# A change to a kernel

A Trainium2 kernel in raw Bass. Each change is traced through the code before it is run; then its result is given, and at the end why.

## The inputs

From the reference program:

~~~python
D_MODEL = 1024
BATCH = 1
SEQ = 256
DEPTH = 2
PLE_DIM = 256
FOX_HEADS = 8
FOX_HEAD_DIM = 64
FOX_WIDTH = FOX_HEADS * FOX_HEAD_DIM
Q_BLOCK = 128
POOL_WINDOWS = (2, 4, 8, 16)
POOL_GROUPS = 4
POOL_GROUP_DIM = 128
POOL_WIDTH = POOL_GROUPS * POOL_GROUP_DIM
GDN_HEADS = 4
GDN_HEAD_DIM = 128
GDN_WIDTH = GDN_HEADS * GDN_HEAD_DIM
GDN_CONV = 4
GDN_CHUNK = 64
N_BRANCHES = 3
IN_SPLITS = (3 * FOX_WIDTH, FOX_HEADS, POOL_WIDTH, 3 * GDN_WIDTH, GDN_HEADS, GDN_HEADS, GDN_WIDTH, N_BRANCHES * D_MODEL)
IN_WIDTH = sum(IN_SPLITS)
PEER_HEADS = 8
PEER_KEYS = 128
PEER_N_EXPERTS = PEER_KEYS * PEER_KEYS
PEER_QUERY_DIM = 256
PEER_HALF = PEER_QUERY_DIM // 2
PEER_TOPK = 16
PEER_TOKEN_BLOCK = 128
DEEPNORM_ALPHA = (2 * DEPTH) ** 0.25
DEEPNORM_BETA = (8 * DEPTH) ** -0.25
LN_EPS = 1e-5
RMS_EPS = 1e-6
L2_EPS = 1e-6
kernel_name = "hybrid_fox_pool_gdn_peer_deepnorm"
_drawn_inputs = setup_inputs
def setup_inputs(seed: int = 0) -> dict:
    key = jax.random.key(seed)
    ks = jax.random.split(key, 26)
    f32 = jnp.float32
    nrm = lambda k, shape, s: jax.random.normal(k, shape, f32) * s
    dt = jnp.exp(jax.random.uniform(ks[9], (DEPTH, GDN_HEADS), f32, math.log(1e-3), math.log(1e-1)))
    return {
        "x": nrm(ks[0], (BATCH, SEQ, D_MODEL), 1.0),
        "p": nrm(ks[1], (DEPTH, BATCH, SEQ, PLE_DIM), 1.0),
        "w_in": nrm(ks[2], (DEPTH, D_MODEL, IN_WIDTH), D_MODEL ** -0.5),
        "fox_fb": 3.0 + nrm(ks[3], (DEPTH, FOX_HEADS), 0.5),
        "pool_w": nrm(ks[4], (DEPTH, POOL_GROUPS, POOL_GROUP_DIM, POOL_GROUP_DIM), POOL_GROUP_DIM ** -0.5),
        "pool_scale": 1.0 + nrm(ks[5], (DEPTH, POOL_WIDTH), 0.1),
        "gdn_conv": nrm(ks[6], (DEPTH, GDN_CONV, 1, 3 * GDN_WIDTH), GDN_CONV ** -0.5),
        "gdn_a_log": jnp.log(jax.random.uniform(ks[7], (DEPTH, GDN_HEADS), f32, 1.0, 16.0)),
        "gdn_dt_bias": dt + jnp.log(-jnp.expm1(-dt)),
        "gdn_norm": 1.0 + nrm(ks[8], (DEPTH, GDN_HEAD_DIM), 0.05),
        "w_branch": nrm(ks[10], (DEPTH, N_BRANCHES, FOX_WIDTH, D_MODEL), FOX_WIDTH ** -0.5),
        "w_out": nrm(ks[11], (DEPTH, D_MODEL, D_MODEL), D_MODEL ** -0.5 * DEEPNORM_BETA),
        "ln1_g": 1.0 + nrm(ks[12], (DEPTH, D_MODEL), 0.05),
        "ln1_b": nrm(ks[13], (DEPTH, D_MODEL), 0.02),
        "peer_wq": nrm(ks[14], (DEPTH, D_MODEL, PEER_HEADS * PEER_QUERY_DIM), D_MODEL ** -0.5),
        "peer_k1": nrm(ks[15], (DEPTH, PEER_HEADS, PEER_KEYS, PEER_HALF), PEER_HALF ** -0.5),
        "peer_k2": nrm(ks[16], (DEPTH, PEER_HEADS, PEER_KEYS, PEER_HALF), PEER_HALF ** -0.5),
        "peer_u": nrm(ks[17], (DEPTH, PEER_N_EXPERTS, D_MODEL), D_MODEL ** -0.5),
        "peer_v": nrm(ks[18], (DEPTH, PEER_N_EXPERTS, D_MODEL), DEEPNORM_BETA),
        "ple_gate": nrm(ks[19], (DEPTH, D_MODEL, D_MODEL), D_MODEL ** -0.5),
        "ple_proj": nrm(ks[20], (DEPTH, PLE_DIM, D_MODEL), PLE_DIM ** -0.5 * DEEPNORM_BETA),
        "ln2_g": 1.0 + nrm(ks[21], (DEPTH, D_MODEL), 0.05),
        "ln2_b": nrm(ks[22], (DEPTH, D_MODEL), 0.02),
    }
def setup_inputs(seed=0):
    import zlib
    import numpy as np
    out = dict(_drawn_inputs(seed))
    spreads = {}
    factors = {}
    for name, (base, spread) in spreads.items():
        noise = np.random.default_rng([zlib.crc32(name.encode()), seed]).standard_normal(out[name].shape)
        drawn = base * np.exp(spread * noise) if base else spread * noise
        out[name] = __import__('jax').numpy.asarray(drawn.astype(out[name].dtype))
    for name, factor in factors.items():
        out[name] = (out[name] * factor).astype(out[name].dtype)
    return out
~~~

## The kernel

This version passes the check below. Parts that the changes do not touch are left out, as marked.

~~~python
import itertools
from contextlib import ExitStack
import numpy as np
import concourse.bass as bass
from concourse import mybir
F32 = mybir.dt.float32
F32R = mybir.dt.float32r
U32 = mybir.dt.uint32
ALU = mybir.AluOpType
ACT = mybir.ActivationFunctionType
AX_X = mybir.AxisListType.X
P = 128
D = 1024
KT = D // P
T = 256
NB = T // P
DEPTH = 2
PLE = 256
FH, FD = 8, 64
GH, GD = 4, 128
CHUNK = 64
# ... lines 22 to 29 left out
LEVELS = 6
# ... lines 31 to 38 left out
C_CID = C_DMASK + CHUNK
# ... lines 40 to 49 left out
NPARAM = Q_PT + 2 * T
# ... lines 51 to 56 left out
def steps():
    s = [("hT", b, q) for b in range(2) for q in range(2)]
    s += [("smallT",), ("pool", 0), ("pool", 1), ("small", 0), ("small", 1), ("softplus",)]
    s += [("gdn", 0, 0), ("gdn", 0, 1), ("cum", 0), ("cum", 1), ("cumT",)]
    s += [("gdn", 1, 0), ("gdn", 1, 1), ("gbc", 0), ("gbc", 1)]
    s += [("gdn", 2, 0), ("gdn", 2, 1), ("pooled", 0), ("pooled", 1), ("fq", 0), ("fq", 1), ("poolmix", 0), ("poolmix", 1)]
    s += [("tr", 0, 0), ("tr", 1, 0), ("tr", 2, 0), ("fk", 0), ("fk", 1)]
    s += [("t4", k, 0) for k in range(4)]
    s += [("tr", 0, 1), ("tr", 1, 1), ("tr", 2, 1), ("fv", 0), ("fv", 1)]
    s += [("t4", k, 1) for k in range(4)]
    s += [("lt", 0), ("at", 0), ("lt", 1), ("at", 1), ("wide", 0, 0, 0), ("wide", 0, 0, 1), ("t0", 0), ("t0", 1), ("wide", 0, 1, 0)]
    def fs(b, hp):
        return [("fs", b, hp, j) for j in range(2)]
    def gate(n):
        return [[("gate", n, c, b) for b in range(2)] for c in range(2)]
    def br(n):
        return [[("br", n, c, b) for b in range(2)] for c in range(2)]
    halves = [("wide", i, j, b) for i in range(3) for j in range(4) for b in range(2)][3:]
    def gated(n):
        out = []
        for step in [halves.pop(0) for _ in range(n)]:
            out += [step] + ([("wide_out", step[1], step[3])] if step[2] == 3 and step[1] < 2 else [])
        return out
    def attend(k):
        out = [("shares", *divmod(k - 1, 4))] if 1 <= k < 9 else []
        out += [("fo", *divmod(k - 3, 4))] if k >= 3 else []
        out += [("pt", *divmod(k - 2, 4))] if 2 <= k < 10 else []
        return out + (fs(*divmod(k, 4)) if k < 8 else [])
# ... lines 85 to 92 stand in the diff
        s += [("vn", b, c)] + exponentials(5 + n) + gated(1) + [("o", b, c)]
        s += [("dS", b, c)] + attend(6 + n) + (gated(1) if n < 2 else attend(9)) if n < 3 else attend(10)
    assert not halves
    s += [("late",), ("wide_out", 2, 0), ("wide_out", 2, 1), ("onorm", 0), ("onorm", 1)]
    for group in gate(1) + br(0) + br(1) + [gate(2)[0], [("oT", 0), ("oT", 1)], gate(2)[1]]:
        s += group
    s += br(2)[0] + [("br", 2, 1, 0), ("mT", 0, 0), ("mT", 1, 0), ("br", 2, 1, 1), ("mT", 0, 1)]
# ... lines 100 to 123 left out
    for step in STEPS[first:]:
        if step[0] in kinds:
# ... lines 126 to 134 left out
def first_products(L):
    turns = [[("hT", b, q) for q in range(2)] for b in range(2)]
    def products(b, js):
# ... lines 138 to 149 left out
NBANK = 6
def group_list():
    g = []
    for kind in ("pool", "gdn0", "gdn1", "gdn2", "fq", "fk", "fv"):
        if kind in ("fq", "fk"):
            g.append(([(kind, 0), (kind, 1)], True, [None, (kind, 0), None, (kind, 1)]))
        elif kind[:3] == "gdn":
            st = [("gdn", int(kind[3]), p) for p in range(2)]
# ... lines 158 to 161 left out
    for kind, n in (("gate", 1), ("br", 0), ("br", 1), ("gate", 2), ("br", 2)):
# ... lines 163 to 167 left out
    for hd in range(EH):
        if hd:
            made = ("wq", hd // 2, hd % 2)
# ... lines 171 to 179 left out
GROUPS = group_list()
# ... lines 181 to 190 left out
def dense_splits(lo):
    order = [i for i, g in enumerate(GROUPS) if g[1]]
    at = {}
    for a, b in zip(order, order[1:]):
        st = GROUPS[a][0]
# ... lines 196 to 203 left out
        for j, step in enumerate(steps):
# ... lines 205 to 208 left out
def build(nc, x, weights, params, lnrows, consts, experts, cum_rows, out):
    with ExitStack() as ctx:
# ... lines 211 to 241 left out
        fv = at(3072, 1024).rearrange("p (b n) -> p b n", b=2)
# ... lines 243 to 249 left out
        lt, att, Um = (at(7168 + 512 * i, 512).rearrange("p (b n) -> p b n", b=2) for i in range(3))
# ... lines 251 to 254 left out
        Ym, Xm = (fT[:, :, i, 0:GH * CHUNK] for i in (2, 3))
        Tm = fT[:, :, 2, GH * CHUNK:]
        kbe = at(15372, 1024).rearrange("p (b n) -> p b n", b=2)
# ... lines 258 to 303 left out
        psum = ctx.enter_context(nc.psum_tensor("psum", [P, NBANK, 512], F32))
# ... lines 305 to 310 left out
        after = cst[:, C_AFTER:C_AFTER + P]
# ... lines 312 to 314 left out
        cident = cst[:, C_CID:C_CID + CHUNK]
        def lev(i):
# ... lines 317 to 333 left out
        bank_filled = [sem(f"bank_filled{i}") for i in range(NBANK)]
        bank_drained = [sem(f"bank_drained{i}") for i in range(NBANK)]
# ... lines 336 to 339 left out
        u_init, x1_ready, x_ready = (sem(n) for n in ("u_init", "x1_ready", "x_ready"))
# ... lines 341 to 356 left out
        def place(L, step):
            n = L * len(FILLS) + FILLS.index(step)
            return n % NBANK, n // NBANK
        def bank(L, step):
            return psum[:, place(L, step)[0], :]
        def filled(L, step):
            b, use = place(L, step)
            return bank_filled[b], use + 1
        def drained(L, step):
            b, use = place(L, step)
            return bank_drained[b], use + 1
        def dense_consts(L):
# ... lines 369 to 374 stand in the diff
            n = L * len(RING_PIECES) + RING_PIECES.index(piece)
            return piece_in[n % RAWS], 16 * (n // RAWS + 1)
        def extra_home(L, piece):
            e, j = EXTRAS.index(piece), piece[1]
            if e < HIS:
                return hi_all[:, hi_slot(L, e) * PIECE:][:, 0:PIECE]
            if piece in KEY_PIECES:
                return hidden[:, KT * T + j * PIECE:][:, 0:PIECE]
# ... lines 383 to 437 left out
        def _(sp):
# ... lines 439 to 464 left out
            sp.dma_start(out[P:T, 0:512], h[:, 1, 0:512]).then_inc(out_sent, 16)
            sp.wait_ge(h2_ready, DEPTH * NB)
            sp.dma_start(out[P:T, 512:D], h[:, 1, 512:D]).then_inc(out_sent, 16)
            sp.wait_ge(out_sent, 16 * 3)
        @block.gpsimd
        def _(pool):
# ... lines 471 to 473 left out
            for L in range(DEPTH):
                for step in STEPS:
# ... lines 476 to 484 left out
                    if step == ("gbc", 1):
                        pool.wait_ge(cum_out, 16 * (L + 1))
                        if L:
                            pool.wait_ge(h2_ready, NB * L)
                        every = cum_rows[L].unsqueeze(0)
                        pool.dma_start(cdiag, every[:, :, 0:P].broadcast_to([P, FH, P])).then_inc(cdiag_in, 16)
                        pool.dma_start(ckeys, every.broadcast_to([P, FH, T])).then_inc(ckeys_in, 16)
                        pool.wait_ge(cdiag_in, 16 * (L + 1))
                        nc.gpsimd.tensor_tensor(cdiag, cdiag, each(cmask, FH), ALU.add).then_inc(cmask_added, 1)
                        pool.wait_ge(ckeys_in, 16 * (L + 1))
# ... lines 495 to 502 stand in the diff
                        pool.wait_ge(*filled(L, ("pt", 1, 3)))
                        pool.dma_start(lnr[:, :], lnrows[L, 0]).then_inc(ln_in, 16)
                    if step == ("select", 0):
                        pool.wait_ge(h1_ready, NB * (L + 1))
                        pool.dma_start(lnr[:, :], lnrows[L, 1]).then_inc(ln_in, 16)
                    if kind == "row":
# ... lines 509 to 512 left out
                        if n in (5, 6, 7):
                            pool.wait_ge(*filled(L, (("wq0", 1), ("wq", 0, 1), ("wq", 1, 0))[n - 5]))
# ... lines 515 to 535 left out
                    if kind == "ln2" and step[1] == 1 and L + 1 < DEPTH:
                        pool.wait_ge(*filled(L, ("pp", 1, 1)))
# ... lines 538 to 546 left out
        def _(pe):
            mm, tp = nc.tensor.matmul, nc.tensor.transpose
# ... lines 549 to 597 left out
            def gate_piece(L, g, j, ps, b):
# ... lines 599 to 602 left out
                if b:
                    read(L, g, j, ends[b])
            def embedding_piece(L, g, j, blocks):
                w = whole(L, g, j)
                for ps, b in blocks:
                    for i in range(2):
                        k = 2 * j + i
                        ends[b] = mm(ps, h1w[:, k, b * P:(b + 1) * P], w[:, i * 512:(i + 1) * 512], start=k == 0, stop=k == KT - 1)
                read(L, g, j, ends[1])
            def turn(L, b, q):
                bk, use = place(L, ("hT", b, q))
                if use:
                    pe.wait_ge(bank_drained[bk], use)
                if L:
                    pe.wait_ge(h2_ready, (L - 1) * NB + b + 1)
                else:
                    pe.wait_ge(x_in[b], 16)
                for j in range(4):
# ... lines 621 to 626 stand in the diff
                    if kind == "hT":
                        turn(L, *step[1:])
                        continue
                    if kind == "poolw":
                        _, b, j = step
                        bk, use = place(L, ("pool", b))
                        if j == 0:
                            if use:
                                pe.wait_ge(bank_drained[bk], use)
                            for q in range(2):
                                pe.wait_ge(*drained(L, ("hT", b, q)))
                        token_major(L, GROUP_OF["pool", b], [j], hT, [(psum[:, bk, :], b)], KT, False, 0)
                        if j == 3:
                            ends[b].then_inc(bank_filled[bk], 1)
                        elif b:
                            read(L, GROUP_OF["pool", b], j, ends[b])
# ... lines 643 to 658 left out
                    if kind == "experts":
# ... lines 660 to 665 left out
                        def weigh(r, i, ends):
# ... lines 667 to 672 left out
                            last.then_inc(acc_filled if ends else row_used, 1)
# ... lines 674 to 684 left out
                    if kind == "wqh":
                        bk, use = place(L, ("wq",) + step[1:])
                        pe.wait_ge(bank_drained[bk], use)
                        query_half(L, GROUP_OF[("wq",) + step[1:]], psum[:, bk, :], 0)
                        continue
                    if kind == "pgw":
                        _, c, j = step
                        blocks = []
                        for b in range(2):
                            bk, use = place(L, ("pg", c, b))
                            if j == 0:
                                pe.wait_ge(bank_drained[bk], use)
                            blocks.append((psum[:, bk, :], b))
                        embedding_piece(L, GROUP_OF["pg", c, 0], j, blocks)
                        if j == 3:
                            for b in range(2):
                                ends[b].then_inc(bank_filled[place(L, ("pg", c, b))[0]], 1)
                        continue
                    if kind == "wide":
# ... lines 704 to 707 left out
                        if j == 3:
                            ends[b].then_inc(wide_filled, 1)
                        continue
                    if kind == "outa":
                        j = step[1]
                        halves = []
                        for b in range(NB):
                            bk, use = place(L, ("out", 0, b))
                            pe.wait_ge(bank_drained[bk], use)
                            pe.wait_ge(*drained(L, ("mT", b, 0)))
                            halves.append((psum[:, bk, :], b))
                        token_major(L, GROUP_OF["out", 0, 0], [j], hT, halves, KT, False, 0)
                        read(L, GROUP_OF["out", 0, 0], j, ends[1])
                        continue
                    if kind == "o":
                        _, b, c = step
                        n = 2 * b + c
                        rows = slice(c * CHUNK, (c + 1) * CHUNK)
                        pe.wait_ge(vnew_ready, 4 * L + n + 1)
                        for hd in range(GH):
                            cs, own = slice(hd * P, (hd + 1) * P), slice(hd * CHUNK, (hd + 1) * CHUNK)
# ... lines 729 to 741 stand in the diff
                        continue
                    if use:
                        pe.wait_ge(bank_drained[bk], use)
                    if both:
                        other = step[:-1] + (1,)
                        bk2, use2 = place(L, other)
                        if use2:
                            pe.wait_ge(bank_drained[bk2], use2)
# ... lines 750 to 795 left out
                    elif kind == "pooled":
                        pe.wait_ge(*dense_consts(L))
                        pe.wait_ge(*drained(L, ("pool", 1)))
                        for i in range(2):
                            g = 2 * step[1] + i
                            cs = slice(g * P, (g + 1) * P)
# ... lines 802 to 804 left out
                    elif kind == "poolmix":
                        pe.wait_ge(*drained(L, ("pooled", step[1])))
                        for i in range(2):
                            g = 2 * step[1] + i
                            last = mm(ps[:, i * T:(i + 1) * T], par[:, Q_PW + g * P:Q_PW + (g + 1) * P], pooledT[:, g, :], start=True, stop=True)
                    elif kind == "tr":
                        _, k3, b = step
                        pe.wait_ge(silu_ready, 3 * L + k3 + 1)
                        for hd in range(GH):
                            last = tp(ps[:, hd * P:(hd + 1) * P], cT[:, 4 * k3 + hd, b * P:(b + 1) * P], ident)
                    elif kind == "t4":
                        _, k4, b = step
                        pe.wait_ge(*drained(L, ("tr", k4 // 2, b)))
                        for hd in range(GH):
                            last = tp(ps[:, hd * P:(hd + 1) * P], tmp4[:, k4, hd * P:(hd + 1) * P], ident)
                    elif kind in ("lt", "at"):
                        b = step[1]
                        moving = 3 if kind == "lt" else 0
                        pe.wait_ge(*drained(L, ("t4", 2, b)))
                        pe.wait_ge(*drained(L, ("t4", moving, b)))
                        for hd in range(GH):
# ... lines 826 to 864 stand in the diff
                        rows = slice(c * CHUNK, (c + 1) * CHUNK)
                        pe.wait_ge(*drained(L, ("wT", c)))
                        if n:
                            pe.wait_ge(*drained(L, ("dS", (n - 1) // 2, (n - 1) % 2)))
                            for hd in range(GH):
                                cs = slice(hd * P, (hd + 1) * P)
                                t0 = (2 * hd + c) * P
                                mm(ps[:, cs], pairs[:, b, t0:t0 + P], Sm[:, n % 2, cs], start=hd == 0, stop=False, skip_group_check=True)
                        for hd in range(GH):
                            cs, own = slice(hd * P, (hd + 1) * P), slice(hd * CHUNK, (hd + 1) * CHUNK)
                            last = mm(ps[0:CHUNK, cs], Um[rows, b, own], vb[rows, b, cs], start=not n, stop=True, skip_group_check=True)
                    elif kind == "dS":
                        _, b, c = step
                        rows = slice(c * CHUNK, (c + 1) * CHUNK)
                        pe.wait_ge(vnew_ready, 4 * L + 2 * b + c + 1)
                        for hd in range(GH):
                            cs = slice(hd * P, (hd + 1) * P)
# ... lines 882 to 887 left out
                    elif kind == "fs":
# ... lines 889 to 893 left out
                        for ps2, j in blocks:
                            rows = slice(j * FD, (j + 1) * FD)
# ... lines 896 to 903 left out
                    elif kind == "fo":
                        _, b, hp = step
                        pe.wait_ge(*drained(L, ("pt", b, hp)))
                        pe.wait_ge(*drained(L, ("fv", 1)))
# ... lines 908 to 945 left out
                    last.then_inc(bank_filled[bk], 1)
        @block.scalar
        def _(act):
# ... lines 949 to 964 left out
            def split_hi(L, piece):
# ... lines 966 to 973 left out
                AC(w_hi[:, n % HIS, :], raw[:, raw_slot(L, piece), :], ACT.Copy).then_inc(w_hi_ready, 1)
            def columns_hi(L, b, q):
                hi, _ = split_target(("hT", b, q))
                act.wait_ge(*filled(L, ("hT", b, q)))
                AC(hi, bank(L, ("hT", b, q)).rearrange("p (k t) -> p k t", k=4), ACT.Copy).then_inc(act_hi_ready, 1)
            act.sem_inc(dot_used, TOPK)
            for L in range(DEPTH):
                for step in ACT_STEPS:
# ... lines 982 to 988 left out
                    if step == ("smallT",):
# ... lines 990 to 992 left out
                        AC(w_small[:, 0, :], par[:, Q_WS:Q_WS + KT * 16], ACT.Copy).then_inc(small_hi_ready, 1)
# ... lines 994 to 998 left out
                    if kind == "wide_out":
                        _, i, b = step
                        act.wait_ge(wide_filled, NB * (3 * L + i) + b + 1)
                        to = (zs[:, b, :], first_gate[:, b, :], gates[:, 0, b, 512:D])[i]
                        AC(to, acc[:, b * 512:(b + 1) * 512], ACT.Sigmoid if i == 2 else ACT.Copy).then_inc(wide_drained, 1)
# ... lines 1004 to 1031 left out
                    if kind == "o":
                        _, b, c = step
                        rows = slice(c * CHUNK, (c + 1) * CHUNK)
                        act.wait_ge(o_filled, 4 * L + 2 * b + c + 1)
                        made = bank(L, ("vn", b, c))[CHUNK:P, :]
                        AC(om[rows, b, :], made, ACT.Copy).then_inc(o_ready, 1)
# ... lines 1038 to 1057 left out
                    if kind == "row":
# ... lines 1059 to 1068 left out
                        AC(diag[:, i % 4, :], ident, ACT.Copy, scale=gw[:, i:i + 1]).then_inc(diag_ready, 1)
# ... lines 1070 to 1073 left out
                    if kind == "experts":
# ... lines 1075 to 1077 left out
                        def head(r, beside, looped=True):
                            act.wait_ge(wts_ready, r + (g0 + 1))
                            act.nop(nofuse=True)
                            AC(wst[:, :], wts[:, bass.ds(r * TOPK + b * RANKS, TOPK)], ACT.Copy).then_inc(wts_staged, 1)
                            act.wait_ge(wts_staged, r + (L * EH + 1))
                            act.nop(nofuse=True)
                            for i in range(TOPK):
# ... lines 1085 to 1092 left out
                                AC(diag[:, i % 4, :], ident, ACT.Copy, scale=gw[:, i:i + 1]).then_inc(diag_ready, 1)
# ... lines 1094 to 1119 left out
                    bk, use = place(L, step)
                    done = bank_drained[bk]
# ... lines 1122 to 1130 left out
                    if kind == "tr":
                        _, k3, b = step
                        if k3 < 2:
                            n = L * 4 + b * 2 + k3 + 1
                            act.wait_ge(*filled(L, step))
# ... lines 1136 to 1145 left out
                    act.wait_ge(*filled(L, step))
# ... lines 1147 to 1163 left out
                    elif kind == "pool":
                        last = AC(poolx[:, step[1], :], ps, ACT.Copy)
                    elif kind == "gdn":
# ... lines 1167 to 1169 left out
                        last = AC(cin[:, 2 * p:2 * p + 2, 3:3 + T], ps.rearrange("p (k t) -> p k t", k=2), ACT.Copy)
                    elif kind == "pooled":
                        last = AC(pooledT[:, 2 * step[1]:2 * step[1] + 2, :], ps.rearrange("p (k t) -> p k t", k=2), ACT.Copy)
                    elif kind == "fq":
                        last = AC(fq[:, 2 * step[1]:2 * step[1] + 2, :], ps.rearrange("p (k t) -> p k t", k=2), ACT.Copy, scale=FD ** -0.5)
                    elif kind == "fk":
                        last = AC(fk[:, 2 * step[1]:2 * step[1] + 2, :], ps.rearrange("p (k t) -> p k t", k=2), ACT.Copy)
                    elif kind == "fv":
                        last = AC(fv[:, step[1], :], ps, ACT.Copy)
                    elif kind == "t4":
# ... lines 1180 to 1191 stand in the diff
                    elif kind == "vn":
                        _, b, c = step
                        rows = slice(c * CHUNK, (c + 1) * CHUNK)
                        AC(vnew[rows, b, :], ps[0:CHUNK, :], ACT.Copy).then_inc(vnew_ready, 1)
                        continue
                    elif kind == "pt":
                        _, b, hp = step
                        w = 2 * (b + 1) * P
                        last = AC(fP[:, hp % 2, 0:w], ps[:, 0:w], ACT.Copy)
                    elif kind == "gate":
                        _, n, c, b = step
                        if n == 2:
                            act.wait_ge(*drained(L, ("br", 0, c, b)))
# ... lines 1205 to 1223 left out
                    last.then_inc(done, 1)
# ... lines 1225 to 1227 left out
        def _(dve):
            TT, TS, STT, CP = nc.vector.tensor_tensor, nc.vector.tensor_scalar, nc.vector.scalar_tensor_tensor, nc.vector.tensor_copy
# ... lines 1230 to 1236 left out
            def numbers(L, g, half, n, r):
# ... lines 1238 to 1244 left out
                TS(idxu[:, bass.ds(g * TOPK + half * HALF, HALF)], idxf[:, ks], float(L * NE), None, ALU.add).then_inc(idx_ready, 1)
# ... lines 1246 to 1295 left out
            def statistics(src, whole=None):
# ... lines 1297 to 1302 left out
                TS(mv[:, 1:2], mv[:, 1:2], LN_EPS, None, ALU.add).then_inc(var_ready, 1)
                yield
            def norm(src, r, b, n, ready):
# ... lines 1306 to 1308 left out
                if n == 4 * DEPTH:
                    STT(h[:, b, 0:512], r[:, 0:512], rstd[:, 0:1], lnr[:, D:D + 512], ALU.mult, ALU.add).then_inc(h2_half, 1)
                    STT(h[:, b, 512:D], r[:, 512:D], rstd[:, 0:1], lnr[:, D + 512:2 * D], ALU.mult, ALU.add).then_inc(ready, 1)
                else:
                    STT(h[:, b, :], r, rstd[:, 0:1], lnr[:, D:2 * D], ALU.mult, ALU.add).then_inc(ready, 1)
            def split_lo(L, piece):
                n, s = split_number(L, piece), raw_slot(L, piece)
                dve.wait_ge(w_hi_ready, n + 1)
                TT(w_lo[:, s, :], raw[:, s, :], w_hi[:, n % HIS, :].bitcast(F32), ALU.subtract).then_inc(w_lo_ready, 1)
            def columns_lo(L, b, q):
# ... lines 1319 to 1321 left out
                TT(lo, bank(L, step).rearrange("p (k t) -> p k t", k=4), hi.bitcast(F32), ALU.subtract).then_inc(bank_drained[place(L, step)[0]], 1)
            dve.sem_inc(diag_ready, 1)
            for L in range(DEPTH):
                for step in DVE_STEPS:
# ... lines 1326 to 1338 left out
                    if kind == "softplus":
# ... lines 1340 to 1346 left out
                        TS(spu, spe, 1.0, None, ALU.add).then_inc(sp_one, 1)
# ... lines 1348 to 1359 left out
                    if kind == "onorm":
# ... lines 1361 to 1365 left out
                        TS(oss[:, b, :], oss[:, b, :], 1.0 / GD, RMS_EPS, ALU.mult, ALU.add).then_inc(oss_ready, 1)
# ... lines 1367 to 1369 left out
                        TT(o, o, heads(zs[:, b, :]), ALU.mult).then_inc(on_ready, 1)
# ... lines 1371 to 1394 left out
                    if kind == "ln2":
# ... lines 1396 to 1407 left out
                        for c in range(2):
                            cs = slice(c * 512, (c + 1) * 512)
# ... lines 1410 to 1420 left out
                    if kind == "row":
# ... lines 1422 to 1428 left out
                        nc.vector.tensor_tensor_reduce(slot[:, 0:D], slot[:, 0:D], h[:, 0, :], 1.0, 0.0, ALU.mult, ALU.add, dots[:, i:i + 1]).then_inc(dot_ready, 1)
# ... lines 1430 to 1443 left out
                    if kind == "experts":
                        b = step[1]
                        n0 = (L * NB + b) * RANKS
                        def head(r, beside, looped):
# ... lines 1448 to 1452 left out
                            for i in range(TOPK):
# ... lines 1454 to 1456 left out
                                nc.vector.tensor_tensor_reduce(slots[i % RING][:, 0:D], slots[i % RING][:, 0:D], h[:, b, :], 1.0, 0.0, ALU.mult, ALU.add, dots[:, i:i + 1]).then_inc(dot_ready, 1)
# ... lines 1458 to 1473 left out
                    bk, use = place(L, step)
                    done = bank_drained[bk]
# ... lines 1476 to 1489 left out
                    if step in HI_STEPS:
# ... lines 1491 to 1502 left out
                        last.then_inc(done, 1)
                    elif step == ("h1T", 0, 1):
                        dve.wait_ge(*filled(L, step))
                        CP(h1w[:, 4:8, 0:P], ps.rearrange("p (k t) -> p k t", k=4)).then_inc(done, 1)
                    elif kind == "small":
                        dve.wait_ge(*filled(L, step))
                        TT(sm[:, step[1], :], ps[:, 0:16], par[:, Q_BIAS:Q_BIAS + 16], ALU.add).then_inc(done, 1)
                    elif kind == "cum":
                        b = step[1]
                        dve.wait_ge(*filled(L, step))
                        TS(cneg[:, b, :], ps[:, 0:12], -1.0, None, ALU.mult)
                        CP(cpos[:, b, :], ps[:, 8:16]).then_inc(done, 1)
                    elif kind == "gbc":
                        b = step[1]
                        dve.wait_ge(*drained(L, ("cum", b)))
                        dve.wait_ge(*filled(L, step))
                        dve.wait_ge(*dense_consts(L))
                        CP(glast[:, b, :].rearrange("p (h c) -> p c h", h=4), ps[:, T:T + 8].rearrange("p (c h) -> p c h", c=2))
                        for hd in range(GH):
                            cs = slice(hd * CHUNK, (hd + 1) * CHUNK)
                            last = STT(DT[:, b, cs], ps[:, cs], cneg[:, b, 8 + hd:9 + hd], dmask, ALU.add, ALU.add)
                        last.then_inc(done, 1)
                    elif kind == "tr":
                        _, k3, b = step
                        if k3 < 2:
# ... lines 1528 to 1531 left out
                            TS(ssq[:, b, cols], ssq[:, b, cols], L2_EPS, None, ALU.add).then_inc(ss_ready, 1)
                            if k3 == 0:
                                dve.wait_ge(ecum_ready, L * NB + b + 1)
                                if b:
                                    dve.wait_ge(*filled(L, ("t4", 3, 0)))
# ... lines 1537 to 1546 left out
                        else:
                            dve.wait_ge(*filled(L, step))
                            outs = ((vb[:, b, :], beta[:, b, :]),)
                        for dst, scale in outs:
                            last = TT(heads(dst), heads(ps), over(scale, GD), ALU.mult)
                        last.then_inc(done, 1)
                    elif kind == "lt":
                        b = step[1]
                        dve.wait_ge(*dense_consts(L))
                        dve.wait_ge(dt_ready, 2 * (L * NB + b + 1))
                        dve.wait_ge(*filled(L, step))
                        TT(lt[:, b, :], ps[:, 0:T], DT[:, b, :], ALU.mult).then_inc(done, 1)
                        dve.wait_ge(*drained(L, step))
                        link(TT(heads(Um[:, b, :]), heads(lt[:, b, :]), each(lev(0), GH), ALU.mult))
                        TT(heads(Xm[:, b, :]), heads(lt[:, b, :]), each(lev(1), GH), ALU.mult).then_inc(x1_ready, 1)
                        TT(heads(Um[:, b, :]), heads(Um[:, b, :]), each(cident, GH), ALU.add).then_inc(u_init, 1)
                    elif kind == "at":
                        b = step[1]
# ... lines 1565 to 1574 stand in the diff
                        dve.wait_ge(*filled(L, step))
                        if n == 0:
                            last = CP(Sm[:, 1, :], ps)
                        else:
                            for hd in range(GH):
                                cs = slice(hd * P, (hd + 1) * P)
                                last = STT(Sm[:, (n + 1) % 2, cs], Sm[:, n % 2, cs], egl[:, b, 2 * hd + c:2 * hd + c + 1], ps[:, cs], ALU.mult, ALU.add)
                        last.then_inc(done, 1)
                    elif kind == "fs":
# ... lines 1584 to 1588 left out
                        dve.wait_ge(*filled(L, step))
                        if j == 0 and hp >= 2:
                            dve.wait_ge(*filled(L, ("pt", b, hp - 2)))
                        elif j == 0 and b:
                            dve.wait_ge(*filled(L, ("pt", 0, hp + 2)))
                        STT(fE[:, hp % 2, j, 0:w], ps[:, 0:w], cneg[:, b, hd:hd + 1], ckeys[:, hd, :] if b else cdiag[:, hd, :], ALU.add, ALU.add).then_inc(done, 1)
                        if j:
                            dve.wait_ge(*drained(L, ("fs", b, hp, 0)))
                            dve.wait_ge(*drained(L, step))
                            nc.vector.tensor_reduce(fmax[:, b, 2 * hp:2 * hp + 2], fE[:, hp % 2, :, 0:w], AX_X, ALU.max, negate=True).then_inc(fmax_ready, 1)
                    elif kind == "br":
                        _, n, c, b = step
                        cs = slice(c * 512, (c + 1) * 512)
                        g = gate_of(n, c, b)
                        dve.wait_ge(*filled(L, step))
                        if n:
                            dve.wait_ge(*drained(L, ("gate", n, c, b)))
                        else:
                            dve.wait_ge(*((wide_drained, NB * (3 * L + 2) + b + 1) if c else (late_ready, 2 * L + 2)))
                        if n == 0:
                            TT(merged[:, b, cs], ps, g, ALU.mult).then_inc(done, 1)
                        else:
                            TT(g, ps, g, ALU.mult).then_inc(done, 1)
# ... lines 1612 to 1617 left out
                    elif kind == "out":
                        _, c, b = step
                        cs = slice(c * 512, (c + 1) * 512)
                        dve.wait_ge(*filled(L, step))
                        STT(rr[:, b, cs], h[:, b, cs], ALPHA, ps, ALU.mult, ALU.add).then_inc(done, 1)
                    elif kind == "pg":
                        _, c, b = step
                        cs = slice(c * 512, (c + 1) * 512)
# ... lines 1626 to 1634 left out
    same = r // CHUNK == t // CHUNK
# ... lines 1636 to 1649 left out
        for kind, (rb, tb) in enumerate(((0, 0), (0, 1), (1, 1))):
# ... lines 1651 to 1676 left out
    columns = [o_pool, o_gdn, o_gdn + BW, o_gdn + 2 * BW, o_z, 0, BW, 2 * BW]
# ... lines 1678 to 1680 left out
    for L in range(DEPTH):
        def put(step, w, by_tile=False):
# ... lines 1683 to 1687 left out
        for step, start in zip((("pool", 0), ("gdn", 0, 0), ("gdn", 1, 0), ("gdn", 2, 0), ("wide", 0, 0, 0), ("fq", 0), ("fk", 0), ("fv", 0)), columns):
# ... lines 1689 to 1697 left out
        for hd in range(EH):
# ... lines 1699 to 1728 left out
~~~

## The check

Each version is built for the chip and then run in the instruction-level simulator with its race detector on. The run must end, and the outputs must be finite and agree with the reference within bounds. A version can fail by a data race, a semaphore race, a deadlock, NaN or inf, wrong values, a read of memory that it has not written, or a refusal by the build. The simulator fills memory that was never written with NaN and refuses most reads of bytes that still belong to an earlier tile. The race detector takes semaphore waits and drains, with what follows from them, as order. Queue order serves between TensorE's matmuls and transposes, except in the row-tile case below; on another engine it does not order a compute instruction's write after an earlier compute instruction's read, whatever the distance. It also counts as data races, when nothing orders them, two engines on one PSUM bank and 32-partition quadrant, reads included; two matmuls from different row tiles of one tiling mode into one bank and quadrant; and two Pool instructions in which different Q7 cores both read or both write the same 16 partitions, the cores being counted from each operand's start partition. A wait on an engine's compute instruction covers its earlier compute instructions. Most reads of SBUF or PSUM bytes last written under another tensor's name are refused, padding included.

## Change 1, to the kernel above

~~~diff
--- before.py
+++ after.py
@@ -85,8 +85,8 @@
     def exponentials(k):
         return [("exps", *divmod(k, 4))] if k < 8 else []
     for lev in range(1, LEVELS):
-        s += [("y", lev, c) for c in range(2)] + gated(1) + attend(lev - 1) + exponentials(lev - 1)
-        s += [(k, lev, c) for k in (("ty", "uy") if lev < LEVELS - 1 else ("uy",)) for c in range(2)] + gated(2)
+        s += [("y", lev, b) for b in range(2)] + attend(lev - 1) + gated(1) + exponentials(lev - 1)
+        s += ([("ty", lev), ("uy", lev)] if lev < LEVELS - 1 else [("uy", lev, b) for b in range(2)]) + gated(2)
     s += [("wT", 0), ("wT", 1)] + attend(5)
     for n in range(4):
         b, c = n // 2, n % 2
@@ -369,6 +369,8 @@
             return (consts_back, 16 * L) if L else (consts_in, 16)
         def landed(L, n):
             return slot_in[n % RING], 16 * (L * NB * RANKS // RING + n // RING + 1)
+        def half_rows(c):
+            return slice(c * CHUNK, (c + 1) * CHUNK)
         def loaded(L, piece):
             if piece in EXTRAS:
                 return extra_in[EXTRAS.index(piece)], 16 * (L + 1)
@@ -495,8 +497,8 @@
                         nc.gpsimd.tensor_tensor(ckeys[:, :, P:T], ckeys[:, :, P:T], each(cmask, FH), ALU.add).then_inc(cmask_added, 1)
                     if kind == "y" and step[2] and step[1] < LEVELS - 1:
                         pool.wait_ge(*dense_consts(L))
-                        for c in range(2):
-                            pool.wait_ge(*filled(L, ("y", step[1], c)))
+                        for b in range(2):
+                            pool.wait_ge(*filled(L, ("y", step[1], b)))
                         for b in range(2):
                             nc.gpsimd.tensor_tensor(heads(Xm[:, b, :]), heads(lt[:, b, :]), each(lev(step[1] + 1), GH), ALU.mult).then_inc(x_ready, 1)
                     if step == ("mT", 0, 0):
@@ -621,6 +623,50 @@
                     last = tp(psum[:, bk, j * P:(j + 1) * P], h[:, b, (4 * q + j) * P:(4 * q + j + 1) * P], ident)
                 last.then_inc(bank_filled[bk], 1)
             ends = [None, None]
+            def across(L, banks, left, right, swap):
+                for hd in range(GH):
+                    cs = slice(hd * CHUNK, (hd + 1) * CHUNK)
+                    for b in range(2):
+                        for c in range(2):
+                            rows, made = half_rows(c), half_rows(1 - c if swap[b] else c)
+                            to = slice(b * T + hd * CHUNK, b * T + (hd + 1) * CHUNK)
+                            yield mm(bank(L, banks[b])[made, to], left[rows, b, cs], right(rows, b, cs), start=True, stop=True)
+            def chunk_inverse(L, step):
+                kind = step[0]
+                level = step[1] if kind != "t0" else 0
+                made = [step, ("uy", level)] if kind == "ty" else [step[:-1] + (b,) for b in range(2)]
+                for st in made:
+                    bk, use = place(L, st)
+                    if use:
+                        pe.wait_ge(bank_drained[bk], use)
+                if kind == "t0":
+                    pe.wait_ge(*dense_consts(L))
+                    pe.wait_ge(u_init, L * NB + NB)
+                elif kind == "y" and level == 1:
+                    pe.wait_ge(x1_ready, L * NB + NB)
+                    for b in range(2):
+                        pe.wait_ge(*drained(L, ("t0", b)))
+                elif kind == "y":
+                    pe.wait_ge(x_ready, (L * (LEVELS - 2) + level - 1) * NB)
+                    pe.wait_ge(*drained(L, ("ty", level - 1)))
+                else:
+                    for b in range(2):
+                        pe.wait_ge(*drained(L, ("y", level, b)))
+                    if level > 1:
+                        pe.wait_ge(*drained(L, ("uy", level - 1)))
+                if kind == "t0":
+                    products = across(L, made, Um, lambda rows, b, cs: cident[rows, :], (0, 1))
+                elif kind == "y":
+                    products = across(L, made, Xm, lambda rows, b, cs: Tm[rows, b, cs], (0, 1))
+                elif kind == "uy":
+                    products = across(L, made, Ym, lambda rows, b, cs: Um[rows, b, cs], (0, 1))
+                else:
+                    t_products = across(L, [step] * 2, Um, lambda rows, b, cs: Ym[rows, b, cs], (0, 0))
+                    u_products = across(L, made[1:] * 2, Ym, lambda rows, b, cs: Um[rows, b, cs], (1, 1))
+                    products = itertools.chain.from_iterable(zip(t_products, u_products))
+                products = list(products)
+                ends[0], ends[1] = products[-2 if kind == "ty" else -3], products[-1]
+                ends[0].then_inc(bank_filled[place(L, step)[0]], 1)
             for L in range(DEPTH):
                 for step in PE_STEPS[L]:
                     kind = step[0]
@@ -729,13 +775,19 @@
                             last = mm(bank(L, ("vn", b, c))[CHUNK:P, cs], att[rows, b, own], vnew[rows, b, cs], start=not n, stop=True, skip_group_check=True)
                         last.then_inc(o_filled, 1)
                         continue
+                    if kind in ("t0", "y", "ty", "uy"):
+                        if step[-1] == 1 and kind != "ty" or kind == "uy" and step[1] < LEVELS - 1:
+                            ends[1].then_inc(bank_filled[place(L, step)[0]], 1)
+                        else:
+                            chunk_inverse(L, step)
+                        continue
                     if kind in NO_BANK:
                         continue
                     bk, use = place(L, step)
                     ps = psum[:, bk, :]
                     if kind == "pg":
                         continue
-                    both = kind in ("t0", "y", "ty", "uy", "wT", "fs", "fv", "gate") or kind == "out" and step[1] == 0 or kind == "br" and step[1:3] != (2, 1)
+                    both = kind in ("wT", "fs", "fv", "gate") or kind == "out" and step[1] == 0 or kind == "br" and step[1:3] != (2, 1)
                     blocks = [(ps, step[-1])]
                     if both and step[-1]:
                         ends[1].then_inc(bank_filled[bk], 1)
@@ -826,39 +878,15 @@
                             for c in range(2):
                                 cs = slice(hd * P + c * CHUNK, hd * P + (c + 1) * CHUNK)
                                 last = mm(ps[c * CHUNK:(c + 1) * CHUNK, hd * CHUNK:(hd + 1) * CHUNK], fT[:, b, 2, cs], fT[:, b, 3, cs] if kind == "lt" else qw[:, b, 0, 2 * hd + c, :], start=True, stop=True)
-                    elif kind in ("t0", "y", "ty", "uy", "wT"):
-                        for c in range(2):
-                            if kind == "t0":
-                                pe.wait_ge(*dense_consts(L))
-                                pe.wait_ge(u_init, L * NB + NB)
-                            elif kind == "wT":
-                                pe.wait_ge(*drained(L, ("uy", LEVELS - 1, c)))
-                            elif kind == "y" and step[1] == 1:
-                                pe.wait_ge(x1_ready, L * NB + NB)
-                                pe.wait_ge(*drained(L, ("t0", c)))
-                            elif kind == "y":
-                                pe.wait_ge(x_ready, (L * (LEVELS - 2) + step[1] - 1) * NB)
-                                pe.wait_ge(*drained(L, ("ty", step[1] - 1, c)))
-                            else:
-                                pe.wait_ge(*drained(L, ("y", step[1], c)))
-                                if step[1] > 1:
-                                    pe.wait_ge(*drained(L, ("uy", step[1] - 1, c)))
+                    elif kind == "wT":
+                        for b in range(2):
+                            pe.wait_ge(*drained(L, ("uy", LEVELS - 1, b)))
                         for b in range(2):
                             for hd in range(GH):
                                 cs = slice(hd * CHUNK, (hd + 1) * CHUNK)
                                 for ps2, c in blocks:
-                                    rows = slice(c * CHUNK, (c + 1) * CHUNK)
-                                    to = ps2[rows, b * T + hd * CHUNK:b * T + (hd + 1) * CHUNK]
-                                    if kind == "t0":
-                                        ends[c] = mm(to, Um[rows, b, cs], cident[rows, :], start=True, stop=True)
-                                    elif kind == "y":
-                                        ends[c] = mm(to, Xm[rows, b, cs], Tm[rows, b, cs], start=True, stop=True)
-                                    elif kind == "ty":
-                                        ends[c] = mm(to, Um[rows, b, cs], Ym[rows, b, cs], start=True, stop=True)
-                                    elif kind == "uy":
-                                        ends[c] = mm(to, Ym[rows, b, cs], Um[rows, b, cs], start=True, stop=True)
-                                    else:
-                                        ends[c] = mm(ps2[:, b * T + hd * CHUNK:b * T + (hd + 1) * CHUNK], kbe[rows, b, hd * P:(hd + 1) * P], Um[rows, b, cs], start=True, stop=True)
+                                    rows = half_rows(c)
+                                    ends[c] = mm(ps2[:, b * T + hd * CHUNK:b * T + (hd + 1) * CHUNK], kbe[rows, b, hd * P:(hd + 1) * P], Um[rows, b, cs], start=True, stop=True)
                     elif kind == "vn":
                         _, b, c = step
                         n = 2 * b + c
@@ -1180,12 +1208,15 @@
                         _, k4, b = step
                         to, made = (fT[:, b, k4, :], ps) if k4 > 1 else (qw[:, b, k4], ps.rearrange("p (m n) -> p m n", n=CHUNK))
                         last = AC(to, made, ACT.Copy)
-                    elif kind == "t0":
-                        rows = slice(step[1] * CHUNK, (step[1] + 1) * CHUNK)
-                        last = AC(Tm[rows, :, :], ps[rows, :].rearrange("p (b n) -> p b n", b=2), ACT.Copy)
-                    elif kind == "y":
-                        rows = slice(step[2] * CHUNK, (step[2] + 1) * CHUNK)
-                        last = AC(Ym[rows, :, :], ps[rows, :].rearrange("p (b n) -> p b n", b=2), ACT.Copy)
+                    elif kind in ("t0", "y"):
+                        b = step[-1]
+                        to = Tm if kind == "t0" else Ym
+                        made = ps[:, b * T:(b + 1) * T]
+                        if b:
+                            for c in range(2):
+                                last = AC(to[half_rows(c), b, :], made[half_rows(1 - c), :], ACT.Copy)
+                        else:
+                            last = AC(to[:, b, :], made, ACT.Copy)
                     elif kind == "wT":
                         for b in range(2):
                             last = AC(qw[:, b, 0, step[1]::2, :], heads(ps[:, b * T:(b + 1) * T]), ACT.Copy, scale=-1.0)
@@ -1565,10 +1596,18 @@
                         dve.wait_ge(*filled(L, step))
                         TT(att[:, b, :], ps[:, 0:T], DT[:, b, :], ALU.mult).then_inc(done, 1)
                     elif kind in ("ty", "uy"):
-                        rows = slice(step[2] * CHUNK, (step[2] + 1) * CHUNK)
-                        m = Tm if kind == "ty" else Um
                         dve.wait_ge(*filled(L, step))
-                        TT(m[rows, :, :], m[rows, :, :], ps[rows, :].rearrange("p (b n) -> p b n", b=2), ALU.add).then_inc(done, 1)
+                        made = ps.rearrange("p (b n) -> p b n", b=2)
+                        if kind == "ty":
+                            last = TT(Tm, Tm, made, ALU.add)
+                        elif step == ("uy", LEVELS - 1, 0):
+                            last = TT(Um[:, 0, :], Um[:, 0, :], made[:, 0, :], ALU.add)
+                        else:
+                            bs = slice(1 if step[1] == LEVELS - 1 else 0, 2)
+                            for c in range(2):
+                                rows = half_rows(c)
+                                last = TT(Um[rows, bs, :], Um[rows, bs, :], made[half_rows(1 - c), bs, :], ALU.add)
+                        last.then_inc(done, 1)
                     elif kind == "dS":
                         _, b, c = step
                         n = 2 * b + c
~~~

### Trace

1. Hunks in order.
 - Step list: `y` is now indexed by b, `attend` precedes `gated(1)`, `ty`/`uy` become one step per level below 5, and `("uy", 5, b)` stays paired.
 - `half_rows` is added.
 - Pool: the loop over `y` fills is renamed.
 - PE: adds `across` and `chunk_inverse`, which touch Um, Tm, Xm, Ym, cident and the rotating banks.
 - PE dispatch: new branch; `both` shrinks.
 - PE generic branch: only `wT` remains.
 - ACT: `t0` and `y` drains are per b, with halves crossed for b=1.
 - DVE: `ty` drains whole; `uy` drains crossed halves, except `("uy",5,0)`.

2. Step list and banks. Levels 1 to 4 emit y, y, ty, uy; level 5 emits y, y, uy, uy. `place` takes `FILLS.index(step)`, so eight fewer fills per layer shift later banks. Could a fixed bank number go stale? Every printed use goes through `place`, `bank`, `filled` or `drained`, and uses count as `n // NBANK` across layers. The lines that build FILLS, NO_BANK and the engine lists are left out. No printed line still names an old `("ty", lev, c)` tuple.

3. Moving `attend` ahead of `gated(1)`. Can a cycle arise? At lev=3, attend(2) gives shares(1), pt(0), fs(2); the exps and shares that pt(0) needs belong to earlier levels. fs(2) on DVE waits for pt(0), which PE fills before it. `exponentials(2)` still follows fs(2). The wide steps keep their mutual order, so weight pieces are consumed in the same sequence. The bodies that place the splits are left out; on the printed lines every wait points backward.

4. Dispatch, tested on real tuples. `("t0",0)`: last is 0, so `chunk_inverse`; `("t0",1)` increments from `ends[1]`. `("y",1,0)` and `("y",1,1)` behave alike. `("ty",1)` ends in 1, but `kind != "ty"` excludes it, so it computes. `("uy",1)` and `("uy",4)` only increment. `("uy",5,0)` computes; `("uy",5,1)` increments. Does another step overwrite `ends[1]` between partners? They are adjacent in the list. `made` for `("ty",3)` is `[("ty",3),("uy",3)]`, for `("uy",5,0)` both uy tuples. All are waited on for bank reuse before any product.

5. Which product carries the increment. `across` runs hd, then b, then c: 16 products. The last four are b0c0, b0c1, b1c0, b1c1. `products[-3]` is b0c1, the last into bank b0; `products[-1]` the last into bank b1. For ty, the zip gives 32 alternating t and u; `[-2]` is the last t, `[-1]` the last u. Does b0c1, in row tile 64, cover b0c0 in row tile 0? The check says a wait covers the engine's earlier instructions, and the Trainium skill's TensorE page says matmuls start and complete in program order, row-tiled ones included. Each bank is therefore complete when its semaphore rises.

6. Row tiles in one bank. This is the new hazard, because both c values now share a bank. Bank b0 of `y`, swap 0: rows 0–63 write partitions 0–63 and rows 64–127 write 64–127. Bank b1, swap 1: rows 0–63 write 64–127 and rows 64–127 write 0–63. The ty bank uses swap (0,0): row tile c to half c for both b. The uy bank uses swap (1,1): c to half 1-c for both b. At level 5, `uy` uses (0,1) in two banks. In every bank each quadrant receives just one row tile. The Trainium skill's PSUM page makes the conflict one of bank and quadrant, so none occurs.

7. Accumulation bits. Every product has `start=True, stop=True` and nothing accumulates, so clearing bits over the 2 KiB bank harms no other product; data stays. The columns `b*T + hd*64` run 0 to 511 without overlap.

8. Operand rules. lhsT and rhs share `rows`; the output starts at 0 or 64. Tiles (0,64) and (64,0) are new here, but the position simply follows operand starts at 0/32/64/96, which the TensorE page allows. ACT copies PSUM half 1-c to SBUF half c. DVE's `TT(Um[rows...], Um[rows...], made[half_rows(1 - c)...])` has one SBUF and one PSUM input at different starts. The documented hang and refusal concern two SBUF inputs in different quadrants; here there is one. Only one input is PSUM, also required.

9. Values. t0 for b=1 places Um^T of chunk c in half 1-c; ACT writes `to[half_rows(c), 1]` from `made[half_rows(1 - c)]`, undoing it. y follows the same path. ty is straight and drains straight. uy below level 5 is crossed for both b; `bs` is 0:2. At level 5, b=0 is straight and drained straight; b=1 is crossed with `bs` = 1:2. Shapes agree: [64,2,256] or [64,1,256]. The formulas X^T T, U^T Y and Y^T U are unchanged.

10. Reads on PE. t0 waits `u_init` for both b. y level 1 waits `x1_ready` and both t0 drains. y level 3 in layer 0 waits `x_ready` 4 (two Pool passes of two) and `drained(("ty",2))`. ty waits both y drains, and from level 2 `drained(("uy", level-1))`. For uy at level 5 that names `("uy",4)`, a single tuple that exists. wT waits both `("uy",5,b)`, hence both of DVE's halves, since the last TT increments.

11. Overwrites. Does the uy drain overwrite Um while t products read it? It waits on `products[-1]`, after all 32. The ty drain writes Tm, last read by y, earlier on PE. `("uy",5,0)` writes Um[:,0] after b0c1; the two products left read b=1 only and write the other bank. ACT's next Ym write waits for y fills issued after all uses of the old Ym. Pool overwrites Xm after both y fills.

12. Same-engine order. DVE's uy(l) reads Um from uy(l-1): PE waited on that drain before filling uy(l), and DVE waits on that fill. Tm is chained likewise through y and ty. ACT rewrites of Ym are chained through PE ty, then y. The split halves are disjoint.

13. Weighing. No fault was found. The riskiest new access is two row tiles sharing one bank, closed by `made = ... half_rows(1 - c if swap[b] else c)`, which keeps each quadrant to one row tile. Remaining doubt lies in left-out list builders. The forecast is a pass.

Verdict before the run: it passes the check (chance of passing: 86 in 100).

### Result

The version passed the check. It also gave the right result on a Trainium2 chip.

## Why change 1 passed

A near version failed with a data race:

~~~text
PsumBankConflict: PSUM bank conflict (core 0): PE WRITE(psum) and the earlier PE WRITE(psum) both use PSUM bank 0, partitions 64-95, and nothing orders them: the earlier instruction is PE instruction #765 and engine PE is only synchronized with PE instructions through #743. PSUM collision: two Tensor Engine matmuls from different row tiles (stationary operands at SBUF partitions 64 and 0, tiling mode 64x64) write the same PSUM bank quadrant (partitions 64-127 and 64-127) without ordering. The PE array runs different row tiles of one tiling mode concurrently; on trn2 this is NRT error 1004 (PSUM_COLLISION) at 4 or more fp32 columns per matmul and silently wrong sums at 1-2 columns.
[cut]
~~~

From that version to this one (the hunks that bear on the fault; 5 others are left out):

~~~diff
--- before.py
+++ after.py
@@ -65,5 +65,5 @@
     s += [("tr", 0, 1), ("tr", 1, 1), ("tr", 2, 1), ("fv", 0), ("fv", 1)]
     s += [("t4", k, 1) for k in range(4)]
-    s += [("lt", 0), ("at", 0), ("lt", 1), ("at", 1), ("wide", 0, 0, 0), ("wide", 0, 0, 1), ("t0",), ("wide", 0, 1, 0)]
+    s += [("lt", 0), ("at", 0), ("lt", 1), ("at", 1), ("wide", 0, 0, 0), ("wide", 0, 0, 1), ("t0", 0), ("t0", 1), ("wide", 0, 1, 0)]
     def fs(b, hp):
         return [("fs", b, hp, j) for j in range(2)]
@@ -86,6 +86,6 @@
         return [("exps", *divmod(k, 4))] if k < 8 else []
     for lev in range(1, LEVELS):
-        s += [("y", lev)] + attend(lev - 1) + gated(1) + exponentials(lev - 1)
-        s += [(k, lev) for k in (("ty", "uy") if lev < LEVELS - 1 else ("uy",))] + gated(2)
+        s += [("y", lev, b) for b in range(2)] + attend(lev - 1) + gated(1) + exponentials(lev - 1)
+        s += ([("ty", lev), ("uy", lev)] if lev < LEVELS - 1 else [("uy", lev, b) for b in range(2)]) + gated(2)
     s += [("wT", 0), ("wT", 1)] + attend(5)
     for n in range(4):
@@ -622,6 +623,6 @@
                     last = tp(psum[:, bk, j * P:(j + 1) * P], h[:, b, (4 * q + j) * P:(4 * q + j + 1) * P], ident)
                 last.then_inc(bank_filled[bk], 1)
-            ends, quarter = [None, None], {}
-            def across(L, step, left, right, swap):
+            ends = [None, None]
+            def across(L, banks, left, right, swap):
                 for hd in range(GH):
                     cs = slice(hd * CHUNK, (hd + 1) * CHUNK)
@@ -630,10 +631,10 @@
                             rows, made = half_rows(c), half_rows(1 - c if swap[b] else c)
                             to = slice(b * T + hd * CHUNK, b * T + (hd + 1) * CHUNK)
-                            yield mm(bank(L, step)[made, to], left[rows, b, cs], right(rows, b, cs), start=True, stop=True)
+                            yield mm(bank(L, banks[b])[made, to], left[rows, b, cs], right(rows, b, cs), start=True, stop=True)
             def chunk_inverse(L, step):
                 kind = step[0]
-                level = step[1] if step[1:] else 0
-                pairs_ty = kind == "ty"
-                for st in (step, ("uy", level)) if pairs_ty else (step,):
+                level = step[1] if kind != "t0" else 0
+                made = [step, ("uy", level)] if kind == "ty" else [step[:-1] + (b,) for b in range(2)]
+                for st in made:
                     bk, use = place(L, st)
                     if use:
@@ -644,23 +645,27 @@
                 elif kind == "y" and level == 1:
                     pe.wait_ge(x1_ready, L * NB + NB)
-                    pe.wait_ge(*drained(L, ("t0",)))
+                    for b in range(2):
+                        pe.wait_ge(*drained(L, ("t0", b)))
                 elif kind == "y":
                     pe.wait_ge(x_ready, (L * (LEVELS - 2) + level - 1) * NB)
                     pe.wait_ge(*drained(L, ("ty", level - 1)))
                 else:
-                    pe.wait_ge(*drained(L, ("y", level)))
+                    for b in range(2):
+                        pe.wait_ge(*drained(L, ("y", level, b)))
                     if level > 1:
                         pe.wait_ge(*drained(L, ("uy", level - 1)))
                 if kind == "t0":
-                    *_, last = across(L, step, Um, lambda rows, b, cs: cident[rows, :], (0, 1))
+                    products = across(L, made, Um, lambda rows, b, cs: cident[rows, :], (0, 1))
                 elif kind == "y":
-                    *_, last = across(L, step, Xm, lambda rows, b, cs: Tm[rows, b, cs], (0, 1))
+                    products = across(L, made, Xm, lambda rows, b, cs: Tm[rows, b, cs], (0, 1))
                 elif kind == "uy":
-                    *_, last = across(L, step, Ym, lambda rows, b, cs: Um[rows, b, cs], (0, 1))
+                    products = across(L, made, Ym, lambda rows, b, cs: Um[rows, b, cs], (0, 1))
                 else:
-                    for t_made, u_made in zip(across(L, step, Um, lambda rows, b, cs: Ym[rows, b, cs], (0, 0)),
-                                              across(L, ("uy", level), Ym, lambda rows, b, cs: Um[rows, b, cs], (1, 1))):
-                        last, quarter["uy"] = t_made, u_made
-                last.then_inc(bank_filled[place(L, step)[0]], 1)
+                    t_products = across(L, [step] * 2, Um, lambda rows, b, cs: Ym[rows, b, cs], (0, 0))
+                    u_products = across(L, made[1:] * 2, Ym, lambda rows, b, cs: Um[rows, b, cs], (1, 1))
+                    products = itertools.chain.from_iterable(zip(t_products, u_products))
+                products = list(products)
+                ends[0], ends[1] = products[-2 if kind == "ty" else -3], products[-1]
+                ends[0].then_inc(bank_filled[place(L, step)[0]], 1)
             for L in range(DEPTH):
                 for step in PE_STEPS[L]:
~~~

The easiest place to break is two TensorE row tiles in one PSUM bank and quadrant. In `t0`, `y` and the level-5 `uy`, `swap` is `(0, 1)`. For b=0, operand rows 64–127 write partitions 64–127; for b=1, operand rows 0–63 also write partitions 64–127.

What keeps these apart is `bank(L, banks[b])`, with `made` holding `step[:-1] + (b,)` for each b. Each bank then gets one row tile per quadrant. For `ty` (`(0, 0)`) and the lower `uy` (`(1, 1)`), both b agree on the crossing, so one bank each is enough.

The near version already had the crossed halves but wrote `bank(L, step)[made, to]`, so both b shared a bank. Its message reports this: stationary operands at SBUF partitions 64 and 0, both writing partitions 64–127 of bank 0, unordered. The pair is likely b=0, c=1 and the following b=1, c=0 of such a step; the message does not name the step.

The rule is in the PSUM skill page and the check's text, and the message agrees: queue order does not cover different row tiles of one tiling mode in one bank and quadrant. The crossed drains, such as `made[half_rows(1 - c), :]`, put the halves back, so the values hold.

The trace in hindsight. Step 6 decided it: it followed row tile, half and bank for `y`, `ty` and `uy`.

Step 13 is false in its second sentence, which says that `half_rows(1 - c if swap[b] else c)` "keeps each quadrant to one row tile". The near version has that same expression and collided. The separate bank, `bank(L, banks[b])`, is what keeps `t0`, `y` and the level-5 `uy` legal.

Step 8 is wrong to call tiles (0,64) and (64,0) new, unless it means new to these products: the unchanged `o` (c=0, output at `CHUNK:P`) and `vn` (c=1, output at `0:CHUNK`) already use them. Its conclusion stands.

The counts hold: eight fewer fills, 16 and 32 products, `[-3]` and `[-2]` as last into their banks, `x_ready` 4.

Steps 2, 3 and 4 leaned on left-out lines: how FILLS is built, where the splits fall, and whether partners stay adjacent in `PE_STEPS`. The pass settles those doubts for this version.

To carry over, when a change packs matmuls from several row tiles of one tiling mode into shared PSUM banks, list for each bank and 32-partition quadrant which stationary start partitions write it, over every loop index including the block index `b`, since a crossed output half is safe without a wait or an explicit drain in between only if the bank index separates the crossings that disagree.
